# A change to a kernel

A Trainium2 kernel in raw Bass. Each change is traced through the code before it is run; then its result is given, and at the end why.

## The inputs

From the reference program:

~~~python
D_MODEL = 2048
BATCH = 1
SEQ = 512
DEPTH = 1
CHUNK = 64
Q_BLOCK = 128
N_MIXERS = 3
N_HEADS = 4
HEAD_DIM = 256
ATTN_WIDTH = N_HEADS * HEAD_DIM
DIFF_QK_DIM = HEAD_DIM // 2
D_FF = -(-8 * D_MODEL // (3 * 256)) * 256
RMS_EPS = 1e-6
DIFF_EPS = 1e-5
ALIBI_MAX_EXP = 8.0
HI = lax.Precision.HIGHEST
kernel_name = "chunk_causal_hybrid_fox_stickbreak_diffattn"
_drawn_inputs = setup_inputs
def setup_inputs(seed: int = 0) -> dict:
    key = jax.random.key(seed)
    keys = jax.random.split(key, 20)
    D, H, A = D_MODEL, N_HEADS, ATTN_WIDTH
    n_fox = len(range(0, DEPTH, N_MIXERS))
    n_sb = len(range(1, DEPTH, N_MIXERS))
    n_diff = len(range(2, DEPTH, N_MIXERS))
    def nrm(i, shape, scale):
        return jax.random.normal(keys[i], shape, jnp.float32) * scale
    return {
        "x": nrm(0, (BATCH, SEQ, D), 1.0),
        "norm_mix": 1.0 + nrm(1, (DEPTH, D), 0.02),
        "fox_w_in": nrm(2, (n_fox, D, 3 * A + H), D ** -0.5),
        "fox_b_f": 2.0 + nrm(3, (n_fox, H), 0.5),
        "fox_w_out": nrm(4, (n_fox, A, D), A ** -0.5),
        "sb_w_in": nrm(5, (n_sb, D, 3 * A), D ** -0.5),
        "sb_w_out": nrm(6, (n_sb, A, D), A ** -0.5),
        "diff_w_in": nrm(7, (n_diff, D, 3 * A), D ** -0.5),
        "diff_lambda_q1": nrm(8, (n_diff, DIFF_QK_DIM), 0.1),
        "diff_lambda_k1": nrm(9, (n_diff, DIFF_QK_DIM), 0.1),
        "diff_lambda_q2": nrm(10, (n_diff, DIFF_QK_DIM), 0.1),
        "diff_lambda_k2": nrm(11, (n_diff, DIFF_QK_DIM), 0.1),
        "diff_subln": 1.0 + nrm(12, (n_diff, HEAD_DIM), 0.02),
        "diff_w_out": nrm(13, (n_diff, A, D), A ** -0.5),
        "norm_ffn": 1.0 + nrm(14, (DEPTH, D), 0.02),
        "ffn_w_gate_up": nrm(15, (DEPTH, D, 2 * D_FF), D ** -0.5),
        "ffn_w_down": nrm(16, (DEPTH, D_FF, D), D_FF ** -0.5),
        "final_norm": 1.0 + nrm(17, (D,), 0.02),
    }
def setup_inputs(seed=0):
    import zlib
    import numpy as np
    out = dict(_drawn_inputs(seed))
    spreads = {}
    factors = {'norm_mix': 4.331, 'norm_ffn': 4.0, 'final_norm': 2.822}
    for name, (base, spread) in spreads.items():
        noise = np.random.default_rng([zlib.crc32(name.encode()), seed]).standard_normal(out[name].shape)
        drawn = base * np.exp(spread * noise) if base else spread * noise
        out[name] = __import__('jax').numpy.asarray(drawn.astype(out[name].dtype))
    for name, factor in factors.items():
        out[name] = (out[name] * factor).astype(out[name].dtype)
    return out
~~~

## The kernel

This version passes the check below. Parts that the changes do not touch are left out, as marked.

~~~python
from contextlib import ExitStack
import concourse.bass as bass
from concourse import mybir
F32 = mybir.dt.float32
F32R = mybir.dt.float32r
ALU = mybir.AluOpType
ACT = mybir.ActivationFunctionType
AX = mybir.AxisListType.X
P = 128
SLAB = 2048
RAW = 3
RING = 2
BANK = 512
RMS_EPS = 1e-6
FLT_MAX = 3.4028234e38
QK, VV = 4, 2
PER_HEAD = QK + VV
PASSES = ((0, 0), (0, 1), (1, 0))
class At:
    def __init__(self, off, per=0, i=0):
        assert per % (RAW * RING) == 0
        self.off, self.per, self.i = off, per, i
        self.raw, self.ring = off % RAW, off % RING
    def count(self, more=0):
        return self.per * self.i + (self.off + more)
    def landed(self):
        return (16 * (self.per // RAW)) * self.i + 16 * (self.off // RAW + 1)
    def plus(self, j):
        return At(self.off + j, self.per, self.i)
HALF = 256
# ... lines 31 to 44 left out
        self.first = 8 + 7 * self.nth if r is None else 7 * u
# ... lines 46 to 78 left out
    def count(self, e):
        return counted(SEVENS, SEVENS, self.r, 7 * self.j + self.step(e))
# ... lines 81 to 100 left out
def fox_layer(nc, x, norm_mix, w_in, b_f, w_out, norm_ffn, w_gu, w_down, norm_out, out):
    _, S, D = x.shape
    H = b_f.shape[1]
    A = w_out.shape[1]
    HD = A // H
    F = w_down.shape[1]
    NT, ND = S // P, D // P
# ... lines 108 to 114 stand in the diff
    SCALE = HD ** -0.5
    FIRST_WO = PER_HEAD * H
    FIRST_FFN = FIRST_WO + 2 * NC
# ... lines 118 to 127 left out
    w_in_v = w_in.rearrange("a (c p) n -> p (a c) n", p=P)
# ... lines 129 to 134 left out
    with ExitStack() as ctx:
        def sb(name, shape, dt=F32):
            return ctx.enter_context(nc.sbuf_tensor(name, shape, dt))
        def sem(name):
            return ctx.enter_context(nc.semaphore(name))
        def f32(ap):
            return ap.bitcast(F32)
# ... lines 142 to 155 left out
        hT_both = sb("hT", [P, 2, ND, S], F32R)
        split_both = sb("split", [P, 2, RING, SLAB], F32R)
        hT = [hT_both[:, part, :, :] for part in range(2)]
        split = [split_both[:, part, :, :] for part in range(2)]
        raw = sb("raw", [P, RAW, SLAB])
# ... lines 161 to 178 left out
        xres = xres_flat[:].rearrange("p (t d) -> p t d", d=D)
# ... lines 180 to 182 left out
        vT = sb("vT", [P, NH, S])
        decay_h = sb("decay_h", [P, S], F32R)
        tmp = sb("tmp", [P, 4, BANK])
# ... lines 186 to 188 left out
        wf = sb("wf", [P, ND, H])
        rows = sb("rows", [P, H, 4])
        row_of = sb("row_of", [P, 8])
        head_of = sb("head_of", [P, H])
        bf_all = sb("bf_all", [P, H])
        bf = sb("bf", [P, 1])
# ... lines 195 to 203 stand in the diff
        var = sb("var", [P, NT])
        rstd = sb("rstd", [P, NT])
        warm = f32(decay_s[:])
        ps = ctx.enter_context(nc.psum_tensor("ps", [P, 8, BANK], F32))
        PROJ = (0, 1)
        PVB = (2, 3)
        GATE = PVB[0]
# ... lines 211 to 219 stand in the diff
                                        for t in (hT_both, oT_both, split_both))
        s3_flat = s3_both[:, :].rearrange("p (n a) -> p n a", n=2)
        A11, A12, A21, A22 = (halves(hT_flat, at * SLAB) for at in range(4))
        S1, S2 = halves(oT_flat, 0), halves(oT_flat, SLAB)
        S3, S4 = halves(s3_flat, 0), halves(split_flat, SLAB)
        SEVEN = ((A11, 0), (S1, 1), (S2, 0), (A12, 3), (S3, 0), (S4, 2), (A22, 0))
# ... lines 226 to 271 left out
        DOWN_SEVEN = ((0, 0, 0, 1), (1, 1, 1, 1), (0, 0, 1, -1), (1, 0, 1, 1), (0, 1, 1, -1), (2, 0, 0, 1), (0, 1, 0, 1))
        def y_pair(dn, e):
            _, half, second, _ = DOWN_SEVEN[e]
# ... lines 275 to 278 left out
        LAST_UNIT = Unit(GROUPS - 2, G - 1)
        x_in = [sem(f"x_in{i}") for i in range(NT)]
        gain_in = sem("gain_in")
        wf_in = sem("wf_in")
        bf_in = sem("bf_in")
        raw_in = [sem(f"raw_in{i}") for i in range(RAW)]
        part_in = [sem(f"part_in{i}") for i in range(6)]
        out_done = sem("out_done")
        hi_ready = sem("hi_ready")
        lo_ready = sem("lo_ready")
        slab_used = sem("slab_used")
        const_set = sem("const_set")
        sq_done = sem("sq_done")
        stat = sem("stat")
# ... lines 293 to 300 stand in the diff
        h_turned = sem("h_turned")
        hT_hi = sem("hT_hi")
        hT_done = sem("hT_done")
        pad_hi = sem("pad_hi")
        pad_lo = sem("pad_lo")
        warmed = sem("warmed")
        f_done = sem("f_done")
        gate_v = sem("gate_v")
# ... lines 309 to 312 left out
        v_taken = sem("v_taken")
# ... lines 314 to 363 left out
        d_seeded = sem("d_seeded")
        block = ctx.enter_context(nc.Block())
        def tmp_row(tb):
# ... lines 367 to 395 stand in the diff
                eng.wait_ge(slab_used, at.per * at.i + (n + 1))
            elif n < FIRST_FFN:
                cb, second = divmod(n - FIRST_WO, 2)
                if second:
                    eng.wait_ge(y_done, NT * (cb + 1))
                else:
                    eng.wait_ge(slab_used, FIRST_WO + cb + 1)
            else:
                eng.wait_ge(slab_used, FIRST_WO + NC + (n - FIRST_FFN) + 1)
        def slab(halves, at, part, tile, cols):
            return halves[part][:, at.ring, tile * cols:(tile + 1) * cols]
        @block.sync
        def _(sp):
            def load(at, view, source, first=False):
                if not first:
                    sp.wait_ge(lo_ready, at.count(1 - RAW))
# ... lines 412 to 434 stand in the diff
                a = At(FIRST_WO + j)
                cb, kt = j // 2, (j % 2) * (NK // 2)
                load(a, tile_of(a, BANK), w_out_v[:, kt:kt + NK // 2, cb * BANK:(cb + 1) * BANK])
            for j in range(2):
                load(At(FIRST_FFN + j), tile_of(At(FIRST_FFN + j), P), w_gu_v[:, :, j * F:j * F + P])
            def load_part(r, name, i):
                n, _ = place(r, name, i)
                if name == "plain":
                    up, second, u = i % 4 >= 2, i % 2, 1 + i // 4
                else:
                    up, second, u = name in ("B12", "B22"), name in ("B21", "B22"), i
# ... lines 446 to 557 left out
            for tb in range(NT):
                for q, ready, count in ((2, out_act, 1), (0, out_act, 2), (1, out_dve, 1), (3, out_dve, 2)):
                    sp.wait_ge(ready, 2 * tb + count)
                    sp.dma_start(out_v[:, tb, q * BANK:(q + 1) * BANK], y(tb, q)).then_inc(out_done, 16)
            sp.wait_ge(out_done, 16 * NT * NC)
# ... lines 563 to 573 stand in the diff
            nc.gpsimd.affine_select(out=bound[:], in_=bound[:], compare_op=ALU.is_ge, fill=-FLT_MAX, base=0,
                                    pattern=[[-1, P]], channel_multiplier=1).then_inc(const_set, 1)
            nc.gpsimd.affine_select(out=rows[:], in_=rows[:], compare_op=ALU.not_equal, fill=1.0, base=0,
                                    pattern=[[-32, H], [-1, 4]], channel_multiplier=1).then_inc(const_set, 1)
# ... lines 578 to 583 left out
            for norm in range(2):
                for tb in range(NT):
# ... lines 586 to 589 left out
                    else:
                        pool.wait_ge(sq_done, NT + NT * NC * norm - NT + tb + 1)
                        step(nc.gpsimd.tensor_tensor(out=pairs[:], in0=sumsq[:, tb, 0:2], in1=sumsq[:, tb, 2:4],
                                                     op=ALU.add))
                        step(nc.gpsimd.tensor_tensor(out=v1, in0=pairs[:, 0:1], in1=pairs[:, 1:2], op=ALU.add))
                        total = v1
# ... lines 596 to 608 stand in the diff
                x1, x2 = (slot(place(at.r, name, at.u)[0]) for name in (into, other))
                nc.gpsimd.tensor_tensor(out=turn_of[:], in0=half[:], in1=half[:], op=ALU.add).then_inc(part_turns, 1)
                pool.dma_start(x1, x2, accum_op=ALU.add).then_inc(done, 16)
# ... lines 612 to 682 left out
                sum_of_two(tb)
            for first in (0, 2):
                mean_of_three(first)
# ... lines 686 to 692 stand in the diff
                act.wait_ge(raw_in[at.raw], at.landed())
# ... lines 694 to 712 stand in the diff
                    nc.scalar.activation(tmp_row(tb), ps[:, SC[tb], 0:(tb + 1) * P], ACT.Exp,
                                         bias=negmax[:, tb:tb + 1],
                                         accum_out=rowsum[:, tb:tb + 1]).then_inc(exp_done, 1)
# ... lines 716 to 721 left out
            def take_pT(h):
                for b in range(PT_BANKS):
                    act.wait_ge(pt_done, PT_BANKS * h + (b + 1))
                    nc.scalar.activation(pT[0][:, b * BANK:b * BANK + pt_cols[b]], ps[:, SC[b], 0:pt_cols[b]],
                                         ACT.Copy).then_inc(pt_hi, 1)
            def take_o(h):
                for d in range(NH):
# ... lines 729 to 735 stand in the diff
                fresh = before is None
                if not fresh:
                    split_hi(at.plus(1))
                    softmax(before)
# ... lines 740 to 749 left out
                take_qk(h, at, 2)
                split_hi(at.plus(4))
                if not fresh:
# ... lines 753 to 765 stand in the diff
                act.wait_ge(gate_s, 2)
                nc.scalar.activation(tmp[:, 3, :], tmp[:, 2, :], ACT.Ln, bias=1.0).then_inc(gate_s, 1)
            def square_x(tb):
                act.wait_ge(x_in[tb], 16)
                if tb >= 2:
                    act.wait_ge(sq_done, tb - 1)
# ... lines 772 to 796 stand in the diff
            with act.Fori(1, H) as h:
                head(At(0, PER_HEAD, h), h, before=h - 1)
            wo = At(FIRST_WO)
# ... lines 800 to 815 left out
            for cb in range(NC - 1):
# ... lines 817 to 820 left out
                if cb < NC - 2:
                    split_hi(wo.plus(2 * cb + 4))
            last = NC - 1
            def square_last(tb):
# ... lines 825 to 838 stand in the diff
            def scale_out(tb, cb):
                act.wait_ge(rstd_ready, NT * 2 + tb + 1)
                act.wait_ge(weighted, (0 if cb else NT) + tb + 1)
                nc.scalar.activation(y(tb, cb), y(tb, cb), ACT.Copy,
                                     scale=rstd[:, tb:tb + 1]).then_inc(out_act, 1)
# ... lines 844 to 1055 left out
        @block.vector
        def _(dve):
            def split_lo(at):
# ... lines 1059 to 1079 stand in the diff
            def softmax(h):
                for tb in range(NT):
                    dve.wait_ge(s_done, NT * h + (tb + 1))
# ... lines 1083 to 1099 left out
            def take_pT(h):
                for b in range(PT_BANKS):
                    at = slice(b * BANK, b * BANK + pt_cols[b])
                    dve.wait_ge(pt_hi, PT_BANKS * h + (b + 1))
                    nc.vector.tensor_tensor(pT[1][:, at], ps[:, SC[b], 0:pt_cols[b]], f32(pT[0][:, at]),
                                            ALU.subtract).then_inc(pt_ready, 1)
            def take_o(h):
                for d in range(NH):
# ... lines 1108 to 1114 stand in the diff
                                               ALU.mult, ALU.subtract).then_inc(qk_done, 1)
            def head(at, h, head_col, before=None):
                fresh = before is None
# ... lines 1118 to 1124 stand in the diff
                nc.vector.tensor_scalar(decay_h[:], f32(decay_s[:]), head_col, None,
# ... lines 1126 to 1155 stand in the diff
            dve.wait_ge(stat, 2)
            nc.vector.tensor_scalar(row_of[:, 6:8], row_of[:, 2:4], -1.0, None, ALU.mult).then_inc(stat, 1)
            nc.vector.tensor_tensor(row_of[:, 4:5], row_of[:, 0:1], row_of[:, 1:2], ALU.add).then_inc(stat, 1)
            nc.vector.tensor_tensor(row_of[:, 5:6], row_of[:, 2:3], row_of[:, 3:4], ALU.add).then_inc(stat, 1)
            z, soft, logs, cum, mixed = tmp[:, 0, :], tmp[:, 3, :], tmp[:, 1, :], tmp[:, 2, :], tmp[:, 3, :]
# ... lines 1161 to 1165 left out
            def gate_sums():
                def by_part(t):
                    return t.rearrange("p (n t) -> p n t", n=2)
                dve.wait_ge(f_done, 1)
                nc.vector.tensor_copy(by_part(logs), ps[:, GATE:GATE + 2, HALF:S]).then_inc(gate_v, 1)
                dve.wait_ge(gate_v, 1)
                nc.vector.tensor_tensor(by_part(cum), ps[:, GATE:GATE + 2, 0:HALF], by_part(logs),
                                        ALU.add).then_inc(gate_v, 1)
# ... lines 1174 to 1205 stand in the diff
            wo = At(FIRST_WO)
            split_lo(wo.plus(1))
            softmax(H - 1)
# ... lines 1209 to 1211 left out
            def add(count, cb, bank, tb):
# ... lines 1213 to 1216 left out
            for cb in range(NC - 1):
# ... lines 1218 to 1221 left out
                if cb < NC - 2:
                    split_lo(wo.plus(2 * cb + 4))
            cb = NC - 1
            dve.wait_ge(x_in[cb], 32)
# ... lines 1226 to 1244 stand in the diff
                for cb in (1, 3):
                    nc.vector.scalar_tensor_tensor(y(tb, cb), y(tb, cb), rstd[:, tb:tb + 1],
                                                   gain_out[:, cb * BANK:(cb + 1) * BANK],
                                                   ALU.mult, ALU.mult).then_inc(out_dve, 1)
# ... lines 1249 to 1455 left out
            def fourth_piece(i):
# ... lines 1457 to 1461 left out
                step(into, into, f32(S2[0][:, c]), ALU.add)
                dve.wait_ge(s_sum, 24 + 3 * i + 2)
                step(into, into, f32(S2[1][:, c]), ALU.add)
# ... lines 1465 to 1471 stand in the diff
            sum_piece(1)
            sum_piece(2)
            named_lo(None, 2, "plain", 2)
# ... lines 1475 to 1513 left out
        def _(pe):
            def products(bank, stationary, moving, tiles, first=True, last=True):
                for t in tiles:
                    for sp, mp in PASSES:
                        ins = nc.tensor.matmul(bank, stationary(sp, t), moving(mp, t),
# ... lines 1519 to 1540 stand in the diff
                pe.wait_ge(qk_done, QK * h + QK)
                for tb in range(NT):
                    t, keys = slice(tb * P, (tb + 1) * P), (tb + 1) * P
                    bank = ps[:, SC[tb], 0:keys]
# ... lines 1545 to 1548 left out
            def turn_v(h):
                pe.wait_ge(v_taken, VV * h + VV)
                for b in range(2):
                    for tb in (2 * b, 2 * b + 1):
                        for d in range(NH):
                            col = (tb % 2) * HD + d * P
                            ins = nc.tensor.transpose(ps[:, PVB[b], col:col + P], vT[:, d, tb * P:(tb + 1) * P],
# ... lines 1556 to 1577 left out
            def head(at, h, before=None):
# ... lines 1579 to 1590 left out
                for j in range(3, PER_HEAD):
                    pe.wait_ge(qk_done, QK * h + (j - 1))
                    project(at.plus(j), PROJ[j % 2]).then_inc(slab_used, 1)
            def stay_warm(n, bank=PROJ[0]):
# ... lines 1595 to 1628 stand in the diff
            wo = At(FIRST_WO)
            def mix(cb, tb, tiles, first=False, last=False):
                at = wo.plus(2 * cb)
                return products(ps[:, YB[cb % 2][tb], :], lambda part, k: oT[part][:, k, tb * P:(tb + 1) * P],
                                lambda part, k: slab(split, at.plus(k // 4), part, k % 4, BANK),
                                tiles, first=first, last=last)
# ... lines 1635 to 1649 left out
            for tb in range(NT):
                ins = mix(0, tb, late, last=True)
                ins.then_inc(y_done, 1)
            def half(cb, part, tb):
# ... lines 1654 to 1656 left out
                ins = mix(cb, tb, range(4 * part, 4 * part + 4), first=part == 0, last=part == 1)
                if part == 1:
                    ins.then_inc(y_done, 1)
                elif tb == NT - 1:
                    ins.then_inc(slab_used, 1)
            for cb in range(1, NC - 1):
                for part in range(2):
                    for tb in range(NT):
# ... lines 1665 to 1676 stand in the diff
                for k in tiles:
                    for part in range(2):
                        nc.tensor.matmul(out, slab(split, at, 0, k, P), h_ffn[part][:, h, k, :],
                                         start=k == 0 and part == 0, stop=False)
                pe.wait_ge(lo_ready, at.count(1))
                for k in tiles:
                    ins = nc.tensor.matmul(out, slab(split, at, 1, k, P), h_ffn[0][:, h, k, :],
                                           start=False, stop=k == ND - 1)
                return ins
            def plain_part(n, bank, second):
# ... lines 1687 to 1692 left out
                for k in range(QK8):
                    for part in range(2):
                        ins = nc.tensor.matmul(out, ring(None, 0, n)[:, k * P:(k + 1) * P], h_ffn[part][:, :, QK8 * second + k, :],
# ... lines 1696 to 1739 left out
            def down_product(dn, e):
# ... lines 1741 to 1750 left out
                def passes(part_of_t, parts_of_s, tiles, ends):
                    for i in range(dn.pairs):
                        for tile in tiles:
                            for part in parts_of_s:
                                ins = nc.tensor.matmul(
# ... lines 1756 to 1766 left out
                        passes(1, range(1), [tile], True).then_inc(d_product, 1)
                    return
                passes(0, range(2), range(2), False).then_inc(d_highs, 1)
# ... lines 1770 to 1781 stand in the diff
                plain_part(n, GU[(n // 4 + 1) % 2][n // 2 % 2], n % 2)
            unit(Unit(None, PLAIN))
# ... lines 1784 to 1820 left out
~~~

## The check

Each version is built for the chip and then run in the instruction-level simulator with its race detector on. The run must end, and the outputs must be finite and agree with the reference within bounds. A version can fail by a data race, a semaphore race, a deadlock, NaN or inf, wrong values, a read of memory that it has not written, or a refusal by the build. The simulator fills memory that was never written with NaN and refuses most reads of bytes that still belong to an earlier tile.

## Change 1, to the kernel above

~~~diff
--- before.py
+++ after.py
@@ -108,7 +108,6 @@
     NH = HD // P
     NK = A // P
     NC = D // BANK
-    OWN = (3, 4)
     G = 4
     GROUPS = F // P // G
     FFN = 3 * G
@@ -195,9 +194,10 @@
         negmax = sb("negmax", [P, NT])
         rowsum = sb("rowsum", [P, NT])
         rinv = sb("rinv", [P, NT])
-        sb("mixer_rest", [P, 248])
+        root_row = sb("root_row", [P, S])
         ident = sb("ident", [P, P])
         half = sb("half", [P, 1])
+        gain_col = sb("gain_col", [P, ND])
         turn_of = sb("turn_of", [P, 1])
         sumsq = sb("sumsq", [P, NT, NC])
         pairs = sb("pairs", [P, 2])
@@ -211,9 +211,12 @@
         SC = (4, 5, 6, 7)
         YB = ((0, 1, 7, 4), (2, 3, 5, 6))
         GU = ((2, 3), (0, 1))
+        TURN_BANKS = ((2, 0, 3, 1, 4, 5, 6, 7), (1, 4, 5, 6, 7, 1, 4, 5))
+        FIVE = 5
         def flat(t):
             return t[:, :, :].rearrange("p a b -> p (a b)")
         h_ffn = [flat(t).rearrange("p (h k t) -> p h k t", k=ND, t=HALF) for t in hT]
+        h_both = hT_both[:, :, :, :].rearrange("p n a b -> p n (a b)").rearrange("p n (h k t) -> p n h k t", k=ND, t=HALF)
         def halves(both, at):
             return [both[:, part, at:at + SLAB] for part in range(2)] + [both[:, :, at:at + SLAB]]
         hT_flat, oT_flat, split_flat = (t[:, :, :, :].rearrange("p n a b -> p n (a b)")
@@ -293,8 +296,17 @@
         var_step = sem("var_step")
         rstd_ready = sem("rstd_ready")
         h_ready = sem("h_ready")
-        scaled = sem("scaled")
-        h_pool = sem("h_pool")
+        gain_turned = sem("gain_turned")
+        gain_taken = sem("gain_taken")
+        x_turned = sem("x_turned")
+        x_hi = sem("x_hi")
+        x_lo = sem("x_lo")
+        first_hi = sem("first_hi")
+        first_lo = sem("first_lo")
+        root_spread = sem("root_spread")
+        root_turned = sem("root_turned")
+        root_set = sem("root_set")
+        rescaled = sem("rescaled")
         weighted = sem("weighted")
         out_act = sem("out_act")
         out_dve = sem("out_dve")
@@ -367,29 +379,20 @@
             return tmp[:, :, :].rearrange("p a b -> p (a b)")[:, p_at[tb]:p_at[tb] + (tb + 1) * P]
         pad = oT[0][:, 0:4, :].rearrange("p a b -> p (a b)").rearrange("p (k n) -> p k n", n=P)
         LOW = 16
-        def own_chunks(norm, tb, q):
-            return NT * sum(OWN[:norm]) + OWN[norm] * tb + q + 1
-        def shared_chunks(norm, tb, q):
-            return NT * (norm * NC - sum(OWN[:norm])) + (NC - OWN[norm]) * tb + q - OWN[norm] + 1
-        def wait_normalised(eng, norm, tb, q):
-            if q < OWN[norm]:
-                eng.wait_ge(h_ready, own_chunks(norm, tb, q))
-            else:
-                eng.wait_ge(h_pool, shared_chunks(norm, tb, q))
         COMPLETE = [(0, 2), (1, 2), (0, 0), (1, 0), (0, 3), (0, 1), (1, 3), (1, 1)]
         def squared(q, tile):
             return NT + NT * NC + 2 * q + tile + 1
         def y(tb, cb):
             return xres[:, tb, cb * BANK:(cb + 1) * BANK]
-        def turned(norm, tb, q):
-            if norm == 0 and tb == 1:
-                return (PROJ + PVB)[q], 0
-            before = tb - 1 if norm or tb != 2 else 0
-            return (YB[0] if norm else SC)[q], NT * NC * norm + NC * before + q + 1 if tb else 0
-        def turned_to(part, norm, tb, q):
-            if norm:
-                return h_ffn[part][:, tb // 2, 4 * q:4 * q + 4, (tb % 2) * P:(tb % 2 + 1) * P]
-            return hT[part][:, 4 * q:4 * q + 4, tb * P:(tb + 1) * P]
+        def turned(tb, q):
+            return YB[0][q], NC * (tb - 1) + q + 1 if tb else 0
+        def turned_to(part, tb, q):
+            return h_ffn[part][:, tb // 2, 4 * q:4 * q + 4, (tb % 2) * P:(tb % 2 + 1) * P]
+        def chunk_of(h, c):
+            return ps[:, TURN_BANKS[h][c // 2], (c % 2) * HALF:(c % 2 + 1) * HALF]
+        gain_rows = tmp[:, 0, 0:P]
+        def piece(t, j):
+            return t[:, 0, j * BANK:(j + 1) * BANK]
         def wait_used(eng, at):
             n = at.off
             if n < FIRST_WO:
@@ -412,23 +415,24 @@
                 sp.dma_start(view, source).then_inc(raw_in[at.raw], 16)
             def tile_of(at, cols):
                 return raw[:, at.raw, :].rearrange("p (k n) -> p k n", n=cols)
-            def load_head(h):
+            def load_head(h, start=0):
                 at = At(0, PER_HEAD, h)
-                for j in range(PER_HEAD):
+                for j in range(start, PER_HEAD):
                     a = at.plus(j)
                     col = h * HD + ((j // NH) * A + (j % NH) * P)
                     load(a, tile_of(a, P), w_in_v[:, :, bass.ds(col, P)],
                          first=isinstance(h, int) and j < RAW)
-            for tb in range(NT):
+            def load_x(tb):
                 sp.dma_start(xres[:, tb, :], x_v[:, tb, :]).then_inc(x_in[tb], 16)
-                if tb == 0:
-                    sp.dma_start(gain[:], norm_mix.rearrange("a d -> (a d)").partition_broadcast(P)
-                                 ).then_inc(gain_in, 16)
-                if tb == 1:
-                    with nc.allow_non_contiguous_dma(reason="the gate's four columns"):
-                        sp.dma_start(wf[:], w_in_v[:, :, 3 * A:3 * A + H]).then_inc(wf_in, 16)
+            load_x(0)
+            load_x(1)
+            with nc.allow_non_contiguous_dma(reason="the gate's four columns"):
+                sp.dma_start(wf[:], w_in_v[:, :, 3 * A:3 * A + H]).then_inc(wf_in, 16)
+            load(At(0), tile_of(At(0), P), w_in_v[:, :, 0:P], first=True)
+            load_x(2)
+            load_x(3)
             sp.dma_start(bf_all[:], b_f.rearrange("a h -> (a h)").partition_broadcast(P)).then_inc(bf_in, 16)
-            load_head(0)
+            load_head(0, 1)
             with sp.Fori(1, H) as h:
                 load_head(h)
             for j in range(2 * NC):
@@ -563,11 +567,12 @@
         @block.gpsimd
         def _(pool):
             nc.gpsimd.memset(warm, 0.0).then_inc(const_set, 1)
+            nc.gpsimd.memset(gain_rows, 0.0).then_inc(const_set, 1)
             nc.gpsimd.memset(half[:], -0.5).then_inc(const_set, 1)
             nc.gpsimd.memset(ident[:], 0.0).then_inc(const_set, 1)
             nc.gpsimd.memset(bound[:], FLT_MAX).then_inc(const_set, 1)
             nc.gpsimd.memset(rows[:], 0.0).then_inc(const_set, 1)
-            pool.wait_ge(const_set, 5)
+            pool.wait_ge(const_set, 6)
             nc.gpsimd.affine_select(out=ident[:], in_=ident[:], compare_op=ALU.not_equal, fill=1.0, base=0,
                                     pattern=[[-1, P]], channel_multiplier=1).then_inc(const_set, 1)
             nc.gpsimd.memset(oT[0][:, 0:4, :].bitcast(F32), 0.0).then_inc(const_set, 1)
@@ -596,13 +601,6 @@
                     step(nc.gpsimd.tensor_scalar(v1, total, 1.0 / D, RMS_EPS, ALU.mult, ALU.add))
                     nc.gpsimd.tensor_tensor(out=rstd[:, tb:tb + 1], in0=v1, in1=half[:],
                                             op=ALU.pow).then_inc(rstd_ready, 1)
-                    if tb == 0:
-                        pool.wait_ge(gain_in, 16 * (norm + 1))
-                    for q in range(OWN[norm], NC):
-                        pool.wait_ge(scaled, shared_chunks(norm, tb, q))
-                        nc.gpsimd.tensor_tensor(out=tmp[:, q, :], in0=tmp[:, q, :],
-                                                in1=gain[:, q * BANK:(q + 1) * BANK],
-                                                op=ALU.mult).then_inc(h_pool, 1)
             def part_by_dma(at, j, into, other, done):
                 if at.r is not None or j:
                     pool.wait_ge(part_turns, counted(2, 8, at.r, 2 * at.nth + j))
@@ -686,7 +684,8 @@
                 mean_of_three(first + 1)
                 mean_of_four(first)
                 mean_of_four(first + 1)
-        CONSTS = 9
+        CONSTS = 10
+        IDENT = 7
         @block.scalar
         def _(act):
             def split_hi(at, first=False):
@@ -694,19 +693,17 @@
                 if not first:
                     wait_used(act, at.plus(-RING))
                 nc.scalar.activation(split[0][:, at.ring, :], raw[:, at.raw, :], ACT.Copy).then_inc(hi_ready, 1)
-            def take_hT(norm, tb, chunks=range(NC)):
-                for q in chunks:
-                    act.wait_ge(h_turned, 4 * NT * norm + 4 * tb + q + 1)
-                    nc.scalar.activation(turned_to(0, norm, tb, q),
-                                         ps[:, turned(norm, tb, q)[0], :].rearrange("p (c t) -> p c t", t=P),
+            def take_hT(tb):
+                for q in range(NC):
+                    act.wait_ge(h_turned, NC * tb + q + 1)
+                    nc.scalar.activation(turned_to(0, tb, q),
+                                         ps[:, turned(tb, q)[0], :].rearrange("p (c t) -> p c t", t=P),
                                          ACT.Copy).then_inc(hT_hi, 1)
-            def scale(norm, tb):
-                act.wait_ge(rstd_ready, NT * norm + tb + 1)
-                for q in range(OWN[norm], NC):
-                    if tb:
-                        act.wait_ge(h_turned, 4 * NT * norm + 4 * tb + q - 3)
-                    nc.scalar.activation(tmp[:, q, :], y(tb, q), ACT.Copy,
-                                         scale=rstd[:, tb:tb + 1]).then_inc(scaled, 1)
+            def take_x(h, chunks=range(ND)):
+                for c in chunks:
+                    act.wait_ge(x_turned, 8 * h + c // 2 + 1)
+                    nc.scalar.activation(h_ffn[0][:, h, c, :], chunk_of(h, c), ACT.Copy,
+                                         scale=gain_col[:, c:c + 1]).then_inc(x_hi, 1)
             def softmax(h):
                 for tb in range(NT):
                     act.wait_ge(max_ready, NT * h + (tb + 1))
@@ -729,7 +726,7 @@
                     act.wait_ge(pv_done, NH * h + (d + 1))
                     nc.scalar.activation(oT[0][:, h * NH + d, :], ps[:, PVB[d], :], ACT.Copy).then_inc(o_hi, 1)
             def take_qk(h, at, j):
-                wait_used(act, at.plus(j))
+                act.wait_ge(rescaled, QK * h + (j + 1))
                 nc.scalar.activation(qk[j // NH][0][:, j % NH, :], ps[:, PROJ[j % 2], :], ACT.Copy,
                                      scale=SCALE if j < NH else 1.0).then_inc(qk_hi, 1)
             def head(at, h, before=None):
@@ -753,13 +750,9 @@
                     take_o(before)
                 take_qk(h, at, 3)
                 split_hi(at.plus(5))
-                for j in range(VV):
-                    wait_used(act, at.plus(QK + j))
-                    nc.scalar.activation(vT[:, j, :], ps[:, PROJ[j % 2], :], ACT.Copy).then_inc(v_taken, 1)
-                    if j == 0:
-                        split_hi(at.plus(6))
+                split_hi(at.plus(6))
             def gate_softplus():
-                act.wait_ge(gate_v, 4)
+                act.wait_ge(gate_v, 5)
                 nc.scalar.activation(tmp[:, 1, :], tmp[:, 0, :], ACT.Abs).then_inc(gate_s, 1)
                 act.wait_ge(gate_s, 1)
                 nc.scalar.activation(tmp[:, 2, :], tmp[:, 1, :], ACT.Exp, scale=-1.0).then_inc(gate_s, 1)
@@ -772,25 +765,27 @@
                 nc.scalar.activation(oT[1][:, NC * (tb % 2):NC * (tb % 2) + NC, :],
                                      xres[:, tb, :].rearrange("p (c n) -> p c n", n=BANK),
                                      ACT.Square, accum_out=sumsq[:, tb, 0:1]).then_inc(sq_done, 1)
+            act.wait_ge(const_set, 2)
+            act.dma_start(gain_rows[0:ND, :], norm_mix.rearrange("a (c p) -> (a c) p", p=P)).then_inc(gain_in, 16)
+            act.wait_ge(gain_turned, 1)
+            nc.scalar.activation(gain_col[:], ps[:, SC[3], 0:ND], ACT.Copy).then_inc(gain_taken, 1)
             square_x(0)
-            scale(0, 0)
-            take_hT(0, 0, range(0, NC // 2))
-            square_x(1)
-            take_hT(0, 0, range(NC // 2, NC))
+            act.wait_ge(gain_taken, 1)
+            take_x(0, range(0, 4))
             act.wait_ge(wf_in, 16)
             act.wait_ge(const_set, CONSTS)
             for r in range(4):
                 nc.scalar.activation(pad[:, :, r::32], wf[:], ACT.Copy).then_inc(pad_hi, 1)
-            scale(0, 1)
-            take_hT(0, 1)
+            take_x(0, range(4, ND))
+            act.wait_ge(raw_in[0], 16)
+            for j in range(4):
+                nc.scalar.activation(piece(split[0], j), piece(raw, j),
+                                     ACT.Copy).then_inc(first_hi if j < 3 else hi_ready, 1)
+            take_x(1)
+            split_hi(At(1), first=True)
+            square_x(1)
             square_x(2)
             square_x(3)
-            scale(0, 2)
-            split_hi(At(0), first=True)
-            take_hT(0, 2)
-            scale(0, 3)
-            take_hT(0, 3)
-            split_hi(At(1), first=True)
             act.wait_ge(gate_v, 2)
             act.dma_start(tmp[0:P - LOW, 3, :], tmp[LOW:P, 2, :]).then_inc(gate_moved, 16)
             head(At(0, PER_HEAD, 0), 0)
@@ -825,14 +820,14 @@
                 square(NT * last + tb + 1, last, tb, ps[:, YB[last % 2][tb], :])
             square_last(0)
             square_last(1)
-            take_hT(1, 0)
+            take_hT(0)
             square_last(2)
-            take_hT(1, 1)
+            take_hT(1)
             split_hi(wo.plus(2 * NC))
             split_hi(wo.plus(2 * NC + 1))
             square_last(3)
-            take_hT(1, 2)
-            take_hT(1, 3)
+            take_hT(2)
+            take_hT(3)
             def finish(tb):
                 scale_out(tb, 2)
                 scale_out(tb, 0)
@@ -1059,21 +1054,26 @@
                 dve.wait_ge(hi_ready, at.count(1))
                 nc.vector.tensor_tensor(split[1][:, at.ring, :], raw[:, at.raw, :],
                                         f32(split[0][:, at.ring, :]), ALU.subtract).then_inc(lo_ready, 1)
-            def take_hT(norm, tb):
-                for q in range(4):
-                    n = 4 * NT * norm + 4 * tb + q
-                    dve.wait_ge(hT_hi, n + 1)
-                    nc.vector.tensor_tensor(turned_to(1, norm, tb, q),
-                                            ps[:, turned(norm, tb, q)[0], :].rearrange("p (c t) -> p c t", t=P),
-                                            f32(turned_to(0, norm, tb, q)),
+            def take_hT(tb):
+                for q in range(NC):
+                    dve.wait_ge(hT_hi, NC * tb + q + 1)
+                    nc.vector.tensor_tensor(turned_to(1, tb, q),
+                                            ps[:, turned(tb, q)[0], :].rearrange("p (c t) -> p c t", t=P),
+                                            f32(turned_to(0, tb, q)),
                                             ALU.subtract).then_inc(hT_done, 1)
-            def normalise(norm, tb):
-                dve.wait_ge(rstd_ready, NT * norm + tb + 1)
+            def take_x(h, chunks=range(ND)):
+                for c in chunks:
+                    dve.wait_ge(x_hi, ND * h + c // 2 * 2 + 2)
+                    nc.vector.scalar_tensor_tensor(h_ffn[1][:, h, c, :], chunk_of(h, c), gain_col[:, c:c + 1],
+                                                   f32(h_ffn[0][:, h, c, :]), ALU.mult,
+                                                   ALU.subtract).then_inc(x_lo, 1)
+            def normalise(tb):
+                dve.wait_ge(rstd_ready, NT + tb + 1)
                 if tb == 0:
-                    dve.wait_ge(gain_in, 16 * (norm + 1))
-                for q in range(OWN[norm]):
+                    dve.wait_ge(gain_in, 16 * 2)
+                for q in range(NC):
                     if tb:
-                        dve.wait_ge(h_turned, 4 * NT * norm + 4 * tb + q - 3)
+                        dve.wait_ge(h_turned, NC * tb + q - 3)
                     nc.vector.scalar_tensor_tensor(tmp[:, q, :], y(tb, q),
                                                    rstd[:, tb:tb + 1], gain[:, q * BANK:(q + 1) * BANK],
                                                    ALU.mult, ALU.mult).then_inc(h_ready, 1)
@@ -1108,7 +1108,13 @@
                     dve.wait_ge(o_hi, NH * h + (d + 1))
                     nc.vector.tensor_tensor(oT[1][:, h * NH + d, :], ps[:, PVB[d], :],
                                             f32(oT[0][:, h * NH + d, :]), ALU.subtract).then_inc(o_ready, 1)
-            def take_qk(h, j):
+            def rescale(h, at, j, out, done):
+                wait_used(dve, at.plus(j))
+                nc.vector.tensor_tensor(out, ps[:, PROJ[j % 2], :], root_row[:], ALU.mult).then_inc(done, 1)
+            def take_v_rows(h, at, j):
+                rescale(h, at, QK + j, vT[:, j, :], v_taken)
+            def take_qk(h, at, j):
+                rescale(h, at, j, ps[:, PROJ[j % 2], :], rescaled)
                 dve.wait_ge(qk_hi, QK * h + (j + 1))
                 hi, lo = (part[:, j % NH, :] for part in qk[j // NH])
                 nc.vector.scalar_tensor_tensor(lo, ps[:, PROJ[j % 2], :], SCALE if j < NH else 1.0, f32(hi),
@@ -1118,7 +1124,7 @@
                 if not fresh:
                     split_lo(at.plus(1))
                     softmax(before)
-                take_qk(h, 0)
+                take_qk(h, at, 0)
                 split_lo(at.plus(2))
                 if fresh:
                     gate_decay()
@@ -1126,30 +1132,31 @@
                                         ALU.mult).then_inc(decay_ready, 1)
                 if not fresh:
                     take_v(before)
-                take_qk(h, 1)
+                take_qk(h, at, 1)
                 split_lo(at.plus(3))
                 if not fresh:
                     take_pT(before)
-                take_qk(h, 2)
+                take_qk(h, at, 2)
                 split_lo(at.plus(4))
                 if not fresh:
                     take_o(before)
-                take_qk(h, 3)
+                take_qk(h, at, 3)
                 split_lo(at.plus(5))
+                take_v_rows(h, at, 0)
                 split_lo(at.plus(6))
-            normalise(0, 0)
-            take_hT(0, 0)
-            normalise(0, 1)
+                take_v_rows(h, at, 1)
+            dve.wait_ge(gain_taken, 1)
+            take_x(0, range(0, 4))
             for r in range(4):
                 dve.wait_ge(pad_hi, r + 1)
                 nc.vector.tensor_tensor(pad[:, :, LOW + r::32], wf[:], f32(pad[:, :, r::32]),
                                         ALU.subtract).then_inc(pad_lo, 1)
-            take_hT(0, 1)
-            normalise(0, 2)
-            split_lo(At(0))
-            take_hT(0, 2)
-            normalise(0, 3)
-            take_hT(0, 3)
+            take_x(0, range(4, ND))
+            for j in range(4):
+                dve.wait_ge(first_hi if j < 3 else hi_ready, j + 1 if j < 3 else 1)
+                nc.vector.tensor_tensor(piece(split[1], j), piece(raw, j), f32(piece(split[0], j)),
+                                        ALU.subtract).then_inc(first_lo if j < 3 else lo_ready, 1)
+            take_x(1)
             split_lo(At(1))
             nc.vector.reduce_sum(head_of[:], rows[:], AX).then_inc(stat, 1)
             nc.vector.reduce_sum(row_of[:, 0:4], rows[:].rearrange("p h r -> p r h"), AX).then_inc(stat, 1)
@@ -1174,32 +1181,41 @@
             def gate_decay():
                 dve.wait_ge(gate_moved, 16)
                 dve.wait_ge(gate_v, 2)
-                nc.vector.tensor_scalar(z, cum, bf[:, 0:1], None, ALU.add).then_inc(gate_v, 1)
+                nc.vector.tensor_tensor(cum[0:P - LOW, :], cum[0:P - LOW, :], mixed[0:P - LOW, :],
+                                        ALU.add).then_inc(gate_v, 1)
                 dve.wait_ge(gate_v, 3)
-                nc.vector.tensor_tensor(z[0:P - LOW, :], z[0:P - LOW, :], mixed[0:P - LOW, :],
-                                        ALU.add).then_inc(gate_v, 1)
+                nc.vector.tensor_tensor(z, cum, root_row[:], ALU.mult).then_inc(gate_v, 1)
+                dve.wait_ge(gate_v, 4)
+                nc.vector.tensor_scalar(z, z, bf[:, 0:1], None, ALU.add).then_inc(gate_v, 1)
                 dve.wait_ge(gate_s, 3)
                 nc.vector.scalar_tensor_tensor(logs, z, 0.0, soft, ALU.min, ALU.subtract).then_inc(gate_v, 1)
-                dve.wait_ge(gate_v, 5)
+                dve.wait_ge(gate_v, 6)
                 nc.vector.memset(z, 1.0).then_inc(gate_v, 1)
-                dve.wait_ge(gate_v, 6)
+                dve.wait_ge(gate_v, 7)
                 nc.vector.tensor_tensor_scan(cum, z, logs, 0.0, ALU.mult, ALU.add).then_inc(gate_v, 1)
-                dve.wait_ge(gate_v, 7)
+                dve.wait_ge(gate_v, 8)
                 nc.vector.tensor_copy(decay_h[:], cum).then_inc(gate_v, 1)
-                dve.wait_ge(gate_v, 8)
+                dve.wait_ge(gate_v, 9)
                 nc.vector.tensor_tensor(logs, cum, f32(decay_h[:]), ALU.subtract).then_inc(gate_v, 1)
                 dve.wait_ge(stat, 5)
                 nc.vector.tensor_scalar(mixed, f32(decay_h[:]), row_of[:, 0:1], row_of[:, 5:6], ALU.mult,
                                         ALU.add).then_inc(gate_v, 1)
                 nc.vector.tensor_scalar(z, f32(decay_h[:]), row_of[:, 6:7], row_of[:, 4:5], ALU.mult,
                                         ALU.add).then_inc(gate_v, 1)
-                dve.wait_ge(gate_v, 11)
+                dve.wait_ge(gate_v, 12)
                 nc.vector.scalar_tensor_tensor(decay_t[:], logs, row_of[:, 1:2], mixed, ALU.mult,
                                                ALU.add).then_inc(gate_v, 1)
                 nc.vector.scalar_tensor_tensor(decay_s[:], logs, row_of[:, 7:8], z, ALU.mult,
                                                ALU.add).then_inc(gate_v, 1)
-                dve.wait_ge(gate_v, 13)
+                dve.wait_ge(gate_v, 14)
             gate_sums()
+            for tb in range(NT):
+                dve.wait_ge(rstd_ready, tb + 1)
+                nc.vector.tensor_scalar(vT[:, 0, tb * P:(tb + 1) * P], warm[:, 0:P], rstd[:, tb:tb + 1], None,
+                                        ALU.add).then_inc(root_spread, 1)
+            dve.wait_ge(root_turned, 1)
+            nc.vector.tensor_copy(root_row[:], ps[:, SC[0], :]).then_inc(root_set, 1)
+            dve.wait_ge(root_set, 1)
             head(At(0, PER_HEAD, 0), 0, head_of[:, 0:1])
             with dve.Fori(1, H) as h:
                 head(At(0, PER_HEAD, h), h, head_of[:, bass.ds(h, 1)], before=h - 1)
@@ -1226,19 +1242,19 @@
             def add_last(tb):
                 add(NT * cb + tb + 1, cb, YB[cb % 2][tb], tb)
             add_last(0)
-            normalise(1, 0)
+            normalise(0)
             add_last(1)
-            take_hT(1, 0)
-            normalise(1, 1)
+            take_hT(0)
+            normalise(1)
             add_last(2)
-            take_hT(1, 1)
-            normalise(1, 2)
+            take_hT(1)
+            normalise(2)
             add_last(3)
             split_lo(wo.plus(2 * NC))
-            normalise(1, 3)
+            normalise(3)
             split_lo(wo.plus(2 * NC + 1))
-            take_hT(1, 2)
-            take_hT(1, 3)
+            take_hT(2)
+            take_hT(3)
             def finish(tb):
                 dve.wait_ge(rstd_ready, NT * 2 + tb + 1)
                 dve.wait_ge(gain_in, 16 * 3)
@@ -1465,7 +1481,7 @@
             def fourth_low(i):
                 c = slice(i * S, (i + 1) * S)
                 low(S4[1][:, c], qq[:], f32(S4[0][:, c]), 12 + i + 1)
-            dve.wait_ge(hT_done, 4 * NT * 2)
+            dve.wait_ge(hT_done, NC * NT)
             sum_piece(0)
             named_lo(None, 0, "plain", 0)
             named_lo(None, 1, "plain", 1)
@@ -1519,22 +1535,37 @@
                                                start=first and t == tiles[0] and (sp, mp) == PASSES[0],
                                                stop=last and t == tiles[-1] and (sp, mp) == PASSES[-1])
                 return ins
-            def turn(norm, tb):
+            def turn(tb):
                 for q in range(4):
-                    bank, used = turned(norm, tb, q)
-                    wait_normalised(pe, norm, tb, q)
+                    bank, used = turned(tb, q)
+                    pe.wait_ge(h_ready, NC * tb + q + 1)
                     if used:
                         pe.wait_ge(hT_done, used)
                     for c in range(4):
                         ins = nc.tensor.transpose(ps[:, bank, c * P:(c + 1) * P],
                                                   tmp[:, q, c * P:(c + 1) * P], ident[:])
                     ins.then_inc(h_turned, 1)
-            ALL = slice(0, S)
-            EARLY, LATE = slice(0, S // 2), slice(S // 2, S)
-            def project(at, bank, tokens=ALL, tiles=range(ND)):
-                pe.wait_ge(lo_ready, at.count(1))
-                return products(ps[:, bank, tokens], lambda part, k: slab(split, at, part, k, P),
-                                lambda part, k: hT[part][:, k, tokens], tiles, first=tiles[0] == 0,
+            def turn_x(tb, chunks=range(ND)):
+                h, second = divmod(tb, 2)
+                pe.wait_ge(x_in[tb], 16)
+                for c in chunks:
+                    if h and not second and c % 2 == 0:
+                        if c >= 2 * FIVE:
+                            pe.wait_ge(x_lo, ND + c - 2 * FIVE + 2)
+                        else:
+                            pe.wait_ge(x_lo, 2 * TURN_BANKS[0].index(TURN_BANKS[1][c // 2]) + 2)
+                    ins = nc.tensor.transpose(chunk_of(h, c)[:, second * P:(second + 1) * P],
+                                              xres[:, tb, c * P:(c + 1) * P], ident[:])
+                    if second and c % 2 == 1:
+                        ins.then_inc(x_turned, 1)
+            BOTH = slice(0, 2)
+            EARLY, LATE = 0, 1
+            def project(at, bank, h=BOTH, tiles=range(ND), wait=True):
+                if wait:
+                    pe.wait_ge(lo_ready, at.count(1))
+                out = ps[:, bank, :].rearrange("p (h t) -> p h t", t=HALF)
+                return products(out[:, h, :], lambda part, k: slab(split, at, part, k, P),
+                                lambda part, k: h_ffn[part][:, h, k, :], tiles, first=tiles[0] == 0,
                                 last=tiles[-1] == ND - 1)
             def scores(h):
                 pe.wait_ge(decay_ready, h + 1)
@@ -1595,34 +1626,45 @@
                 for _ in range(n):
                     ins = nc.tensor.matmul(ps[:, bank, :], warm[:, 0:P], warm, start=True, stop=True)
                 ins.then_inc(warmed, 1)
-            def gate(tokens, tiles):
-                out = ps[:, GATE + (tokens == LATE), :].rearrange("p (n t) -> p n t", n=2)
-                for k in tiles:
-                    ins = nc.tensor.matmul(out, pad[:, k, :], hT_both[:, :, k, tokens], start=k == 0, stop=k == ND - 1)
+            def gate(h):
+                out = ps[:, GATE + h, :].rearrange("p (n t) -> p n t", n=2)
+                pe.wait_ge(x_lo, ND * h + 2)
+                for k in range(ND):
+                    pe.wait_ge(x_lo, ND * h + k + 1)
+                    ins = nc.tensor.matmul(out, pad[:, k, :], h_both[:, :, h, k, :], start=k == 0, stop=k == ND - 1)
                 return ins
             first = At(0)
             pe.wait_ge(const_set, 1)
-            stay_warm(4)
+            stay_warm(4, SC[3])
+            pe.wait_ge(const_set, IDENT)
+            pe.wait_ge(gain_in, 16)
+            nc.tensor.transpose(ps[:, SC[3], 0:P], gain_rows, ident[:]).then_inc(gain_turned, 1)
+            turn_x(0, range(0, ND - 2))
+            pe.wait_ge(gain_taken, 1)
+            turn_x(0, range(ND - 2, ND))
+            turn_x(1)
             pe.wait_ge(const_set, CONSTS)
-            turn(0, 0)
-            stay_warm(4)
-            pe.wait_ge(warmed, 2)
-            turn(0, 1)
-            pe.wait_ge(hT_done, 4)
-            stay_warm(2, SC[0])
-            pe.wait_ge(hT_done, 4 * (NT // 2))
             pe.wait_ge(pad_lo, 4)
-            gate(EARLY, range(0, 3 * ND // 4))
-            pe.wait_ge(warmed, 3)
-            turn(0, 2)
-            gate(EARLY, range(3 * ND // 4, ND))
-            project(first, PROJ[0], EARLY, range(0, ND // 2))
-            turn(0, 3)
-            project(first, PROJ[0], EARLY, range(ND // 2, ND))
-            pe.wait_ge(hT_done, 4 * NT)
-            gate(LATE, range(ND)).then_inc(f_done, 1)
+            gate(EARLY)
+            turn_x(2, range(0, 2 * FIVE))
+            for j in range(2):
+                pe.wait_ge(first_lo, j + 1)
+                project(first, PROJ[0], EARLY, range(4 * j, 4 * j + 4), wait=False)
+            turn_x(3, range(0, 2 * FIVE))
+            pe.wait_ge(first_lo, 3)
+            project(first, PROJ[0], EARLY, range(8, 12), wait=False)
+            project(first, PROJ[0], EARLY, range(12, ND))
+            for c in range(2 * FIVE, ND, 2):
+                turn_x(2, range(c, c + 2))
+                turn_x(3, range(c, c + 2))
+            gate(LATE).then_inc(f_done, 1)
             project(first, PROJ[0], LATE).then_inc(slab_used, 1)
-            project(first.plus(1), PROJ[1]).then_inc(slab_used, 1)
+            project(first.plus(1), PROJ[1], tiles=range(0, ND // 2))
+            pe.wait_ge(root_spread, NT)
+            for tb in range(NT):
+                ins = nc.tensor.transpose(ps[:, SC[0], tb * P:(tb + 1) * P], vT[:, 0, tb * P:(tb + 1) * P], ident[:])
+            ins.then_inc(root_turned, 1)
+            project(first.plus(1), PROJ[1], tiles=range(ND // 2, ND)).then_inc(slab_used, 1)
             head(At(0, PER_HEAD, 0), 0)
             with pe.Fori(1, H) as h:
                 head(At(0, PER_HEAD, h), h, before=h - 1)
@@ -1665,12 +1707,12 @@
                         half(cb, part, tb)
             for tb, part in ((0, 0), (1, 0), (0, 1), (1, 1), (2, 0)):
                 half(NC - 1, part, tb)
-            turn(1, 0)
+            turn(0)
             half(NC - 1, 1, 2)
             half(NC - 1, 0, 3)
-            turn(1, 1)
+            turn(1)
             half(NC - 1, 1, 3)
-            turn(1, 2)
+            turn(2)
             def early(at, bank, h, tiles=range(ND)):
                 out = ps[:, bank, h * HALF:(h + 1) * HALF]
                 pe.wait_ge(hi_ready, at.count(1))
@@ -1770,12 +1812,12 @@
                 pe.wait_ge(d_lo, dn.count(e) + 1)
                 passes(1, range(1), range(2), True).then_inc(d_product, 1)
             at = At(FIRST_FFN)
-            pe.wait_ge(hT_done, 4 * NT + 4 * (NT // 2))
+            pe.wait_ge(hT_done, NC * (NT // 2))
             early(at, GU[0][0], 0)
             early(at.plus(1), GU[0][1], 0, range(0, ND // 2))
-            turn(1, 3)
+            turn(3)
             early(at.plus(1), GU[0][1], 0, range(ND // 2, ND))
-            pe.wait_ge(hT_done, 4 * NT * 2)
+            pe.wait_ge(hT_done, NC * NT)
             early(at, GU[0][0], 1).then_inc(slab_used, 1)
             early(at.plus(1), GU[0][1], 1).then_inc(slab_used, 1)
             for n in range(8):
~~~

### Trace

1. The hunks in order:
- `OWN` goes. `mixer_rest` (992 B per partition) becomes `root_row` (2048 B), and `gain_col` (64 B) is new.
- New `TURN_BANKS`, `FIVE` and `h_both`; `scaled` and `h_pool` go, eleven semaphores come.
- `turned`/`turned_to` keep only the second norm; `chunk_of`, `gain_rows` and `piece` are added.
- SP reorders its loads; Pool gains a memset and loses the gain multiply; `CONSTS` is 10.
- ACT: `take_x`, slab 0 in pieces, `take_qk` behind `rescaled`, no V copy.
- DVE: `take_x`, `rescale`, V rows, new `gate_v` counts, `root_row`.
- PE: `turn_x`, split projection, gate by half, root transposes; `hT_done` counts are rebased.

2. Space and sizes. Growth is 2048 + 64 - 992 = 1120 B per partition. The full sum cannot be formed. If the padding served an overlay of the mixer's buffers, `root_row` still gives it more room. The printed lines show no overflow.

3. Constants. Pool memsets are warm 1, `gain_rows` 2, half 3, ident 4, bound 5, rows 6; it waits 6. The ident select makes 7, oT 8, bound 9, rows 10. ACT's DMA waits 2, so it follows the zero fill, and PE waits `IDENT` = 7. All 128 rows of `gain_rows` are written before the transpose. Column c of bank 7 is gain chunk c, and ACT copies 16 columns.

4. Is bank 7 contested at the start? `stay_warm(4, SC[3])` and the gain transpose are both PE writes. The old code waited on `warmed` before transposing over a warmed bank; that wait is gone. The Trainium skill's TensorE page says matmuls start and complete in program order, and a transpose is a matmul in transpose mode. ACT reads after `gain_turned`, and chunks 14 and 15 (bank 7) wait `gain_taken`. No foreign access overlaps.

5. First token half. `turn_x(0)` fills the left part of every chunk in banks 2,0,3,1,4,5,6,7; `turn_x(1)` fills the right part and increments `x_turned` on odd c. For c=0, ACT waits 1; for c=15 it waits 8. DVE waits `c//2*2+2`: 2 for c=0 and c=1, 16 for c=15, so both ACT reads of a bank end before DVE reads it. The PSUM page counts even read against read as a collision, and that pair wait closes it.

6. Second half. `turn_x(2)` targets banks 1,4,5,6,7,1,4,5. For c=0, index 3 gives wait 8, releasing chunks 6 and 7. For c=8, bank 7 gives 16. For c=10 the wait is 16+0+2 = 18, so bank 1's chunks 0 and 1 are low-done; c=12 waits 20 for bank 4; c=14 waits 22 for bank 5. `turn_x(3)` follows in the same banks before the completion increment. Five increments come from the first ten chunks and three from the rest, total 16.

7. Do gate and projection banks collide with pending reads? `gate(EARLY)` writes bank 2 after `x_lo` 2. Before it ends it has waited 16, which frees bank 0 for projection and bank 3 for `gate(LATE)`. The EARLY projection runs to tile 15 before LATE issues its start in bank 0, so clearing that bank's bits harms no open sum. `first.plus(1)` uses bank 1 after `x_lo` 32. Clean.

8. Slab 0. ACT increments `first_hi` three times and `hi_ready` once. DVE mirrors this, ending with `lo_ready` 1. PE takes tiles 0-3, 4-7, 8-11 at `first_lo` 1, 2, 3, and 12-15 at `lo_ready` 1. A piece is 512 columns = four 128-wide tiles. SP's j=3 reuses raw 0 after `lo_ready` 3-2 = 1, the fourth piece.

9. Is there a cycle? DVE order is chunks 0-3, pad, chunks 4-15, pieces, `take_x(1)`, `split_lo(At(1))`. ACT has matching order, and its squares come later. PE's c=10 waits for DVE's `take_x(1)`, whose first five pairs need only transposes already issued. PE's `root_spread` 4 needs `f_done` (already issued), `rstd_ready` 4 and hence the squares, none of which needs the second half of slab 1. No cycle.

10. `root_row`. Zero `warm` plus `rstd[:, tb]` gives token scales across 128 columns; transposition puts them on columns of bank 4 in every partition. Bank 4 was last read before `x_lo` 32. DVE waits `root_turned`, copies, and waits `root_set`. vT is overwritten with V only after that. `decay_s` still holds zeros, because `gate_decay` runs later.

11. Gate arithmetic. In place, `cum[0:112] += mixed` waits `gate_moved` 16, so the DMA's read of `cum` has finished. Counts are 3 sum, 4 multiply, 5 bias, 6 logs, 7 ones, 8 scan, 9 high, 10 low, 11 and 12, then 13 and 14. ACT waits 5; DVE waits 6,7,8,9,12,14 match. Scaling precedes bias, which is the right formula.

12. Heads. `rescale` waits `slab_used`, reads one PSUM input plus SBUF and writes fp32 back: legal. ACT waits `rescaled` 4h+j+1; DVE waits `qk_hi` before rereading. V row 0 needs project 4, which needs `lo_ready` 5 and `qk_done` 3, both earlier on DVE; V row 1 needs `lo_ready` 6, also earlier. `split_hi(at.plus(6))` needs project 4 and its own load in `raw`. `turn_v(h-1)` reads vT before DVE leaves `take_v(before)`, whose body is left out.

13. Second norm. `h_ready`, `h_turned`, `hT_hi` and `hT_done` now start at zero: turn tb=1,q=0 waits `hT_done` 1, tb=3,q=3 waits 12, and the FFN waits 8 and 16. `rstd_ready` still adds 4 for the first norm, and `normalise` uses NT+tb+1. `gain_in` still reaches 16 from the first gain load, so 32 is right for the second. That second load's issuing line is left out.

14. The printed chain closes in value and order. The riskiest access is the reuse of banks 1, 4 and 5 by chunks 10-15, closed by `pe.wait_ge(x_lo, ND + c - 2 * FIVE + 2)`. Residual doubt lies in the dropped `warmed` waits, the total space, and left-out users of rebased counts. The forecast is a pass.

Verdict before the run: it passes the check (chance of passing: 77 in 100).

### Result

The version passed the check. It also gave the right result on a Trainium2 chip.

## Why change 1 passed

A near version failed with a data race:

~~~text
PsumBankConflict: PSUM bank conflict (core 0): DVE READ(ps) and the earlier Activation READ(ps) both use PSUM bank 2, partitions 0-31, and nothing orders them: the earlier instruction is Activation instruction #5 and engine DVE is only synchronized with Activation instructions through #4.
Prior Instruction I-1011 : ACT Activation wait:S[x_turned]>=1 out=[dt.float32r@hT_set+256:[[16384, 128], [1, 256]]] in=[dt.float32@ps_set+1280:[[4096, 128], [1, 256]], 0, dt.float32@gain_col_set+1:[[16, 128], [1, 1]], 0] func=ActivationFunctionType.Copy  update:S[x_hi]++1
[cut]
~~~

From that version to this one:

~~~diff
--- before.py
+++ after.py
@@ -1064,5 +1064,5 @@
             def take_x(h, chunks=range(ND)):
                 for c in chunks:
-                    dve.wait_ge(x_hi, ND * h + c + 1)
+                    dve.wait_ge(x_hi, ND * h + c // 2 * 2 + 2)
                     nc.vector.scalar_tensor_tensor(h_ffn[1][:, h, c, :], chunk_of(h, c), gain_col[:, c:c + 1],
                                                    f32(h_ffn[0][:, h, c, :]), ALU.mult,
~~~

The easiest place to break is a PSUM bank that carries two chunks. `chunk_of` puts chunks 0 and 1 in the two halves of bank 2, and both `take_x` functions read it, ACT for the high part and DVE for the low part. `turn_x` signals `x_turned` only after the odd chunk's right half, so both chunks become readable together.

The near version waited `ND * h + c + 1`. For h=0, c=0 that is `x_hi` 1, which ACT's chunk 0 supplies, so DVE could read bank 2 while ACT was reading chunk 1. The message names this pair: the Activation input at `ps_set+1280` is 1024 + 256, the right half of bank 2, with scale at `gain_col_set+1`. DVE is ordered only through Activation #4, and this read is #5.

The passing line `dve.wait_ge(x_hi, ND * h + c // 2 * 2 + 2)` gives 2 for c=0 and c=1, and 16 for c=14 and c=15. Both ACT reads of a bank are then complete before DVE enters. ACT's next chunk lies in another bank.

The deciding rule is in the message and in the Trainium skill's PSUM page: two engines on one bank and quadrant collide, two reads included, even on disjoint columns. The page adds that on trn2 this raises an error and mostly gives the readers wrong data.

The trace in hindsight. The forecast was right. Step 5 decided it: it computed `c//2*2+2`, gave 2 for chunks 0 and 1, and named the read-against-read rule that the near version broke. Step 14 ranked the reuse of banks 1, 4 and 5 as riskier; its waits 18, 20 and 22 recount correctly.

Step 9 is false in "its squares come later": `square_x(0)` stands before `take_x(0, range(0, 4))`, and only squares 1 to 3 come after `take_x(1)`. The absence of a cycle survives, since that square needs only `x_in[0]`.

Step 2's total, step 12's `take_v` order and step 13's second gain load rested on left-out lines. The pass settles that the build finds space and that this run met no race or deadlock there; the chip also gave the right result.

To carry over. When a change packs two chunks into one PSUM bank and lets ACT and DVE both read it, check that the second engine's wait covers the first engine's accesses to the whole bank, not only to the chunk being read.
